# A change to a kernel

A Trainium2 kernel in Tile. Each change is traced through the code before it is run; then its result is given, and at the end why.

## The inputs

From the reference program:

~~~python
D_MODEL = 2048
BATCH = 1
SEQ = 256
DEPTH = 2
N_HEADS_MLA = 16
QK_NOPE_DIM = 128
QK_ROPE_DIM = 64
V_HEAD_DIM = 128
Q_LORA_RANK = 512
KV_LORA_RANK = 512
ROPE_THETA = 10000.0
Q_BLOCK = 128
LRU_WIDTH = D_MODEL
LRU_HEADS = 16
LRU_BLOCK = LRU_WIDTH // LRU_HEADS
CONV_WIDTH = 4
LRU_C = 8.0
D_FF = 4 * D_MODEL
PLE_DIM = 256
EPS = 1e-6
IN_SPLITS = (Q_LORA_RANK, KV_LORA_RANK + QK_ROPE_DIM, LRU_WIDTH, LRU_WIDTH, D_MODEL, D_MODEL)
D_IN = Q_LORA_RANK + KV_LORA_RANK + QK_ROPE_DIM + 2 * LRU_WIDTH + 2 * D_MODEL
kernel_name = 'hybrid_mla_rglru_gated_parallel'
_drawn_inputs = setup_inputs
def setup_inputs(seed: int = 0) -> dict:
    key = jax.random.key(seed)
    ks = jax.random.split(key, 26)
    f32 = jnp.float32
    def nrm(k, shape, fan_in):
        return jax.random.normal(k, shape, f32) * (fan_in ** -0.5)
    def gain(k, shape):
        return 1.0 + 0.02 * jax.random.normal(k, shape, f32)
    u = jax.random.uniform(ks[13], (DEPTH, LRU_WIDTH), f32, minval=0.9, maxval=0.999)
    a0 = u ** (1.0 / LRU_C)
    lru_lambda = jnp.log(a0) - jnp.log1p(-a0)
    return {
        'x': jax.random.normal(ks[0], (BATCH, SEQ, D_MODEL), f32),
        'p': jax.random.normal(ks[1], (DEPTH, BATCH, SEQ, PLE_DIM), f32),
        'positions': jnp.broadcast_to(jnp.arange(SEQ, dtype=jnp.int32)[None, :], (BATCH, SEQ)),
        'g_mix': gain(ks[2], (DEPTH, D_MODEL)),
        'w_in': nrm(ks[3], (DEPTH, D_MODEL, D_IN), D_MODEL),
        'g_q': gain(ks[4], (DEPTH, Q_LORA_RANK)),
        'w_qb': nrm(ks[5], (DEPTH, Q_LORA_RANK, N_HEADS_MLA * (QK_NOPE_DIM + QK_ROPE_DIM)), Q_LORA_RANK),
        'g_kv': gain(ks[6], (DEPTH, KV_LORA_RANK)),
        'w_kvb': nrm(ks[7], (DEPTH, KV_LORA_RANK, N_HEADS_MLA * (QK_NOPE_DIM + V_HEAD_DIM)), KV_LORA_RANK),
        'conv_w': nrm(ks[8], (DEPTH, CONV_WIDTH, LRU_WIDTH), CONV_WIDTH),
        'conv_b': 0.01 * jax.random.normal(ks[9], (DEPTH, LRU_WIDTH), f32),
        'w_a': nrm(ks[10], (DEPTH, LRU_HEADS, LRU_BLOCK, LRU_BLOCK), LRU_BLOCK),
        'b_a': 0.01 * jax.random.normal(ks[11], (DEPTH, LRU_WIDTH), f32),
        'w_x': nrm(ks[12], (DEPTH, LRU_HEADS, LRU_BLOCK, LRU_BLOCK), LRU_BLOCK),
        'b_x': 0.01 * jax.random.normal(ks[14], (DEPTH, LRU_WIDTH), f32),
        'lru_lambda': lru_lambda,
        'w_out': nrm(ks[15], (DEPTH, D_MODEL, D_MODEL), D_MODEL),
        'g_mlp': gain(ks[16], (DEPTH, D_MODEL)),
        'w_up': nrm(ks[17], (DEPTH, D_MODEL, D_FF), D_MODEL),
        'w_down': nrm(ks[18], (DEPTH, D_FF, D_MODEL), D_FF),
        'g_ple': gain(ks[19], (DEPTH, D_MODEL)),
        'w_ple_gate': nrm(ks[20], (DEPTH, D_MODEL, D_MODEL), D_MODEL),
        'w_ple_proj': nrm(ks[21], (DEPTH, PLE_DIM, D_MODEL), PLE_DIM),
        'g_final': gain(ks[22], (D_MODEL,)),
    }
def setup_inputs(seed=0):
    import zlib
    import numpy as np
    out = dict(_drawn_inputs(seed))
    spreads = {}
    factors = {'g_mix': 5.135,
     'g_q': 8.0,
     'g_kv': 8.0,
     'conv_b': 3.309,
     'b_a': 8.0,
     'b_x': 8.0,
     'g_ple': 8.0,
     'g_final': 2.817}
    for name, (base, spread) in spreads.items():
        noise = np.random.default_rng([zlib.crc32(name.encode()), seed]).standard_normal(out[name].shape)
        drawn = base * np.exp(spread * noise) if base else spread * noise
        out[name] = __import__('jax').numpy.asarray(drawn.astype(out[name].dtype))
    for name, factor in factors.items():
        out[name] = (out[name] * factor).astype(out[name].dtype)
    return out
~~~

## The kernel

This version passes the check below. Parts that the changes do not touch are left out, as marked.

~~~python
import math
from collections import deque
from contextlib import ExitStack, nullcontext
from fractions import Fraction
import concourse.bass as bass
import concourse.tile as tile
from concourse import mybir
from concourse._compat import with_exitstack
from concourse.masks import make_causal_mask, make_identity
F32 = mybir.dt.float32
F32R = mybir.dt.float32r
I32 = mybir.dt.int32
AF = mybir.ActivationFunctionType
ALU = mybir.AluOpType
PSUM = bass.MemoryType.PSUM
P = 128
S = 256
D = 2048
KT = D // P
DEPTH = 2
HEADS = 16
GROUPS = HEADS // 2
D_FF = 8192
CHUNKS = D_FF // D
EPS = 1e-6
ROPE_HALF = 32
THETA = 10000.0
SCALE = 192.0 ** -0.5
NEG = -1.0e30
GELU_C = math.sqrt(2.0 / math.pi)
ROUND = 12582912.0
PC = {}
# ... lines 33 to 39 left out
NPC = _c
HALVES_PER_LAYER = 2 * (4 + 4 + 1 + GROUPS * 10 + 16 + CHUNKS * 32 + 18)
_PI = Fraction(
# ... lines 43 to 58 left out
def _centered(x):
    x = x - math.floor(x)
    return x - 1 if x > Fraction(1, 2) else x
@with_exitstack
def trunk_kernel(ctx: ExitStack, tc: tile.TileContext, xT, pT, pos, par, gfin, invf, wu, out, cfg):
    nc = tc.nc
    const = ctx.enter_context(tc.tile_pool(name="const", bufs=1))
    wraw = ctx.enter_context(tc.tile_pool(name="wraw", bufs=cfg.get("raw", 6)))
    wsp = ctx.enter_context(tc.tile_pool(name="wsp", bufs=cfg.get("sp", 3)))
    tmp = ctx.enter_context(tc.tile_pool(name="tmp", bufs=cfg.get("tmp", 6)))
    att = ctx.enter_context(tc.tile_pool(name="att", bufs=1))
    tiny = ctx.enter_context(tc.tile_pool(name="tiny", bufs=4))
    banks = {
        t: (ctx.enter_context(tc.tile_pool(name=f"ps_{t}", bufs=n, space=PSUM)), n)
        for t, n in (("mm", 3), ("s", 2), ("t", 1), ("o", 1), ("r", 1))
    }
    V, A, T, G = nc.vector, nc.scalar, nc.tensor, nc.gpsimd
    def f(ap):
        return ap.bitcast(F32)
# ... lines 78 to 80 left out
    LA, PD = cfg.get("la", 2), cfg.get("pd", 8)
    def load(h):
        t = wraw.tile([P, 1024], F32, tag="raw", name=f"raw{h}")
        nc.sync.dma_start(out=t, in_=wu[h])
        raws[h] = t
    def load_to(h):
        while nxt["dma"] <= min(h, n_halves - 1):
            load(nxt["dma"])
            nxt["dma"] += 1
    E = {"P": 0.0, "V": 0.0, "A": 0.0, "G": 0.0}
    LATENCY = 0.12
    def split_half(h):
        load_to(h)
        src = raws.pop(h)
        hi = wsp.tile([P, 1024], F32R, tag="hi", name=f"hi{h}")
        lo = wsp.tile([P, 1024], F32R, tag="lo", name=f"lo{h}")
        A.activation(hi, src, AF.Copy)
        E["A"] = max(E["A"], E["P"]) + 0.95
        work(E["A"] + LATENCY - 0.3, E["A"])
        V.tensor_tensor(out=lo, in0=src, in1=f(hi), op=ALU.subtract)
        E["V"] = max(E["V"], E["A"] + LATENCY) + 1.14
        halves[h] = (hi, lo, E["V"] + LATENCY)
    jobs, done = [], {}
    WINDOW = cfg.get("window", 2600) / 1000.0
    STALL = cfg.get("stall", 1000) / 1000.0
    class Job:
        def __init__(self, keys, rank, deps, steps):
            self.keys, self.rank, self.deps, self.steps = keys, rank, deps, deque(steps)
            self.ready = E["P"]
        def start(self):
            if self.deps:
                if any(d not in done for d in self.deps):
                    return None
                self.ready = max([self.ready] + [done[d] for d in self.deps])
                self.deps = ()
            eng = self.steps[0][0]
            return max(E[eng], self.ready + LATENCY)
        def step(self, start):
            eng, cost, fn = self.steps.popleft()
            fn()
            E[eng] = self.ready = start + cost
            if not self.steps:
                jobs.remove(self)
                for k in self.keys:
                    done[k] = self.ready
        def force(self):
            for d in self.deps:
                for j in jobs:
                    if d in j.keys:
                        j.force()
                        break
            while self.steps:
                self.step(self.start())
    def later(key, *steps, deps=(), rank=1, also=()):
        job = Job((key, *also), rank, deps, steps)
        at = len(jobs)
        while at and jobs[at - 1].rank > rank:
            at -= 1
        jobs.insert(at, job)
    def need(key):
        if key not in done:
            next(j for j in jobs if key in j.keys).force()
        E["P"] = max(E["P"], done[key] + LATENCY)
    def work(until_v, until_a):
        until = {"V": until_v, "A": until_a, "G": until_v}
        while True:
            best = None
            for j in jobs:
                at = j.start()
                if at is None:
                    continue
                eng = j.steps[0][0]
                idle = at - E[eng]
                if at < until[eng] and (idle < 0.02 or at < E["P"] + STALL) and (best is None or idle < best[0] - 0.02):
                    best = (idle, at, j)
                    if idle < 0.02:
                        break
            if best is None:
                return
            best[2].step(best[1])
    def half():
        h = nxt["used"]
        nxt["used"] += 1
        while nxt["half"] <= min(h + min(LA, max(h - 1, 0)), n_halves - 1):
            split_half(nxt["half"])
            nxt["half"] += 1
        load_to(h + PD)
        work(E["P"] + WINDOW + 0.9, E["P"] + WINDOW)
        hi, lo, at = halves.pop(h)
        E["P"] = max(E["P"], at)
        return hi, lo
    def mm3(o, wh, wl, ah, al, start, stop):
        T.matmul(o, lhsT=wh, rhs=ah, start=start, stop=False)
        T.matmul(o, lhsT=wh, rhs=al, start=False, stop=False)
        T.matmul(o, lhsT=wl, rhs=ah, start=False, stop=stop)
        E["P"] += 0.328
    def mm_half(ps, act, s):
        hi, lo = half()
        for kk in range(8):
            k = 8 * s + kk
            need((act[1], k))
            c = slice(kk * P, (kk + 1) * P)
            both = act[0][:, k].rearrange("p a s -> p (a s)")
            if k == 15:
                T.matmul(ps[:, 0:S], lhsT=lo[:, c], rhs=act[0][:, k, 0, :], start=False, stop=False)
            T.matmul(ps, lhsT=hi[:, c], rhs=both, start=k == 0, stop=k == 15)
            if k < 15:
                T.matmul(ps[:, 0:S], lhsT=lo[:, c], rhs=act[0][:, k, 0, :], start=False, stop=False)
            E["P"] += 0.325
    readers = {}
    def bank(tag, name, key):
        pool, bufs = banks[tag]
        last = readers.setdefault(tag, [])
        if len(last) >= bufs:
            need(last[-bufs])
        last.append(key)
        return pool.tile([P, 512], F32, tag=tag, name=name)
    def mm_bank(name, key):
        return bank("mm", name, key)
    def mm_tile(name, key, act):
        ps = mm_bank(name, key)
        for i in range(2):
            mm_half(ps, act, i)
        return ps
    def mm_tiles(name, act, hooks=(), crossed=False):
        ps = []
        for i in range(4):
            t, s = (i % 2, i // 2) if crossed else (i // 2, i % 2)
            if s == 0:
                ps.append(mm_bank(f"{name}_{t}", (name, t)))
            mm_half(ps[t], act, s)
            if s == 1:
                yield t, ps[t]
            if i < len(hooks) and hooks[i] is not None:
                hooks[i]()
    def plus(o, ps):
        d = {}
        def copy():
            d["o"] = o()
            A.activation(d["o"], ps[:, S:512], AF.Copy)
        def add():
            V.tensor_tensor(out=d["o"], in0=ps[:, 0:S], in1=d["o"], op=ALU.add)
        return ("A", 0.27, copy), ("V", 0.36, add)
    def mm_pair(name, act, to, hooks=(), crossed=False):
        d = {}
        def part(t):
            if t == 0:
                d["t"] = to()
            return d["t"][:, t * S:(t + 1) * S]
        for t, ps in mm_tiles(name, act, hooks, crossed):
            later((name, t), *plus(lambda t=t: part(t), ps), deps=((name, 0),) if t else (), rank=-1)
        return d, ((name, 0), (name, 1))
    def dup(r, n=2):
        return r.unsqueeze(1).to_broadcast([P, n, S])
    def wide(t):
        return t.rearrange("p (a s) -> p a s", s=S)
    def t512(name):
        return tmp.tile([P, 512], F32, tag="t", name=name)
    def t256(name):
        return tmp.tile([P, S], F32, tag="h", bufs=cfg.get("tmp2", 3), name=name)
    x = const.tile([P, KT, S], F32, name="x")
    bufA, bufB = (const.tile([P, KT, 2, S], F32R, name=n) for n in ("bufA", "bufB"))
    parT = const.tile([P, DEPTH * NPC], F32, name="parT")
    gf = const.tile([P, KT], F32, name="gf")
    nc.sync.dma_start(out=parT, in_=par)
    nc.sync.dma_start(out=x[:, 0:2, :], in_=xT[:, 0:2, :])
    load_to(0)
    for c in (slice(2, 4), slice(4, 8), slice(8, 12), slice(12, 16)):
        nc.sync.dma_start(out=x[:, c, :], in_=xT[:, c, :])
        if c.start == 4:
            load_to(1)
    nc.sync.dma_start(out=gf, in_=gfin)
    def param(l, n, i=0, w=1):
        c, _ = PC[n]
        c += l * NPC + i
        return parT[:, c:c + w]
    ident = const.tile([P, P], F32, name="ident")
    make_identity(nc, ident)
    ones = const.tile([P, P], F32, name="ones")
    V.memset(ones, 1.0)
    power = const.tile([P, 4], F32, name="power")
    G.memset(power, -0.5)
    mask = const.tile([P, S], F32, name="mask")
    V.memset(mask[:, 0:P], 0.0)
    make_causal_mask(nc, mask[:, P:S], NEG)
    perm = const.tile([P, P], F32, name="perm")
    G.memset(perm, 0.0)
    for j in range(4):
        o = -32 if j % 2 == 0 else 32
        G.affine_select(
            out=perm[:, 32 * j:32 * j + 32], in_=perm[:, 32 * j:32 * j + 32],
            compare_op=ALU.not_equal, fill=-1.0 if j % 2 == 0 else 1.0,
            base=-32 * j + o, pattern=[[-1, 32]], channel_multiplier=1,
        )
    ropeC = const.tile([P, S], F32, name="ropeC")
    ropeS = const.tile([P, S], F32, name="ropeS")
    def rope_tables():
        fr = const.tile([P, 1], F32, name="invf")
        nc.sync.dma_start(out=fr, in_=invf)
        slots = []
        for n, tag in enumerate(("xch", "xcl", "vh", "vl")):
            w = att.tile([P, 512], F32, tag=tag, name=f"rope_w{n}")
            slots += [w[:, 0:S], w[:, S:512]]
# ... lines 284 to 286 left out
        def ts(*a, **kw):
            ops.append(("V", 0.21, lambda: V.tensor_scalar(*a, **kw)))
        def tt(*a, **kw):
            ops.append(("V", 0.35, lambda: V.tensor_tensor(*a, **kw)))
        def rounded(o, src, by):
            ts(out=o, in0=src, scalar1=by, scalar2=ROUND, op0=ALU.mult, op1=ALU.add)
            ts(out=o, in0=o, scalar1=ROUND, scalar2=None, op0=ALU.subtract)
        def less(o, src, kk, c):
            ops.append(("V", 0.35, lambda: V.scalar_tensor_tensor(out=o, in0=kk, scalar=-c, in1=src, op0=ALU.mult, op1=ALU.add)))
        ops.append(("V", 0.21, lambda: V.tensor_copy(ang, posi.bitcast(I32))))
        ts(out=ang, in0=ang, scalar1=fr, scalar2=None, op0=ALU.mult)
        rounded(p2, ang, 2.0 ** -20)
# ... lines 299 to 324 left out
        ts(out=k2, in0=k2, scalar1=-1.0, scalar2=math.pi / 2, op0=ALU.mult, op1=ALU.add)
        ops.append(("A", 1.0, lambda: A.activation(ropeS, k, AF.Sin)))
        ops.append(("A", 1.0, lambda: A.activation(ropeC, k2, AF.Sin)))
        later("rope", *ops, rank=1)
    cl = const.tile([P, DEPTH, 16], F32, name="cl")
    cl2 = const.tile([P, DEPTH, 16], F32, name="cl2")
    hba = const.tile([P, DEPTH, 16], F32, name="hba")
    hbx = const.tile([P, DEPTH, 16], F32, name="hbx")
    def lru_constants():
        work_ = t512("lru_c")
        used = [0]
        def t():
            used[0] += 2 * 16
            return work_[:, used[0] - 32:used[0]].rearrange("p (l n) -> p l n", l=DEPTH)
        def both(n):
            c = PC[n][0]
            return parT.rearrange("p (l n) -> p l n", l=DEPTH)[:, :, c:c + 16]
        lam = both("lam")
        neg, mx, ab, w, d, s, s2, acc = (t() for _ in range(8))
        ops = []
        def ts(out, in0, a, b=None, op0=ALU.mult, op1=ALU.add):
            kw = {} if b is None else {"op1": op1}
            ops.append(("V", 0.09, lambda: V.tensor_scalar(out=out, in0=in0, scalar1=a, scalar2=b, op0=op0, **kw)))
        def tt(out, in0, in1, op=ALU.mult):
            ops.append(("V", 0.1, lambda: V.tensor_tensor(out=out, in0=in0, in1=in1, op=op)))
        ts(hba, both("b_a"), 0.5)
        ts(hbx, both("b_x"), 0.5)
        ts(neg, lam, -1.0)
        ts(mx, neg, 0.0, op0=ALU.max)
        tt(ab, lam, neg, ALU.max)
        ops.append(("A", 0.2, lambda: A.activation(w, ab, AF.Exp, scale=-1.0)))
        ts(d, w, 2.0, op0=ALU.add)
        ops.append(("V", 0.3, lambda: V.reciprocal(ab, d)))
        tt(s, w, ab)
        tt(s2, s, s)
        ts(acc, s2, 1.0 / 17, 1.0 / 15)
        for n in (13, 11, 9, 7, 5, 3, 1):
            tt(acc, acc, s2)
            ts(acc, acc, 1.0 / n, op0=ALU.add)
        tt(acc, acc, s)
        ops.append(("V", 0.1, lambda: V.scalar_tensor_tensor(out=s2, in0=acc, scalar=2.0, in1=mx, op0=ALU.mult, op1=ALU.add)))
        ts(cl, s2, -4.0)
        ts(cl2, s2, -2.0)
        later("lru_c", *ops)
    class Norm:
        def __init__(self, name, n, parts=1, before=None):
            self.name, self.n, self.parts, self.before = name, n, parts, before
            self.acc, self.adds, self.extra = [None] * parts, [[] for _ in range(parts)], []
            self.tiles = {}
        def squares(self, key, src, i=0, deps=(), rank=1, last=False):
            self.adds[i].append(key)
            d = {}
            def square():
                if self.acc[i] is None:
                    d["sq"] = self.acc[i] = const.tile([P, 512], F32, tag="nacc", bufs=2, name=f"nacc_{self.name}_{i}")
                    d["first"] = True
                else:
                    d["sq"] = t512(f"sq_{self.name}")
                A.activation(d["sq"], src(), AF.Square)
            def add():
                if "first" not in d:
                    V.tensor_tensor(out=self.acc[i], in0=self.acc[i], in1=d["sq"], op=ALU.add)
            def fold():
                a = self.acc[i]
                V.tensor_tensor(out=a[:, 0:S], in0=a[:, 0:S], in1=a[:, S:512], op=ALU.add)
            later(key, ("A", 0.52, square), ("V", 0.6, add), deps=deps, rank=0 if last else rank)
            if last:
                later((self.name, "fold", i), ("V", 0.35, fold), deps=tuple(self.adds[i]), rank=0)
        def tile_squares(self, key, src, deps=(), rank=1):
            self.extra.append(key)
            def square():
                self.tiles[key] = t256(f"sq_{self.name}_{len(self.tiles)}")
                A.activation(self.tiles[key], src(), AF.Square)
            later(key, ("A", 0.3, square), deps=deps, rank=rank)
        def root(self, spread=True, where="r"):
            for i in range(self.parts):
                need((self.name, "fold", i))
            ms = bank(where, f"ms_{self.name}", (self.name, "y"))
            w = 2 * self.parts
            for i in range(self.parts):
                for j in range(2):
                    for n, key in enumerate([None] + self.extra):
                        if n:
                            need(key)
                        src = self.tiles[key] if n else self.acc[i]
                        T.matmul(
                            ms[:, 2 * i + j:2 * i + j + 1], lhsT=src[:, j * P:(j + 1) * P], rhs=ones[:, 0:1],
                            start=n == 0, stop=n == len(self.extra),
                        )
            E["P"] += 0.3 * w
            work = tiny.tile([P, 16], F32, tag="nt", bufs=2, name=f"nt_{self.name}")
            used = [0]
            def t():
                used[0] += w
                return work[:, used[0] - w:used[0]]
            v, y = t(), t()
            ops, src = [], ms[:, 0:w]
            def by_parts(o):
                return o.rearrange("p (n j) -> p n j", j=2)
            if self.before is not None:
                need((self.before.name, "y"))
                b, b2 = self.before.y, t()
                bb, bb2 = (o[:, 0:2].unsqueeze(1).to_broadcast([P, self.parts, 2]) for o in (b, b2))
                ops.append(("V", 0.07, lambda: V.tensor_tensor(out=b2[:, 0:2], in0=b, in1=b, op=ALU.mult)))
                ops.append(("V", 0.07, lambda: V.tensor_tensor(out=by_parts(v), in0=by_parts(ms[:, 0:w]), in1=bb2, op=ALU.mult)))
                src = v
            ops += [
                ("V", 0.07, lambda: V.tensor_scalar(out=v, in0=src, scalar1=1.0 / self.n, scalar2=EPS, op0=ALU.mult, op1=ALU.add)),
                ("G", 0.3 + 0.15 * w, lambda: G.tensor_tensor(out=y, in0=v, in1=power[:, 0:w], op=ALU.pow)),
            ]
            if self.before is not None:
                ops.append(("V", 0.07, lambda: V.tensor_tensor(out=by_parts(y), in0=by_parts(y), in1=bb, op=ALU.mult)))
            self.y = y
            def diagonals():
                self.dg = t512(f"dg_{self.name}")
                for i in range(w):
                    V.tensor_scalar(
                        out=self.dg[:, i * P:(i + 1) * P], in0=ident, scalar1=self.y[:, i:i + 1], scalar2=None, op0=ALU.mult,
                    )
            later((self.name, "y"), *ops, rank=-1)
            if spread:
                later((self.name, "dg"), ("V", 0.15 * w, diagonals), deps=((self.name, "y"),), rank=-1)
        def spread(self):
            need((self.name, "dg"))
            rb = bank("o", f"rb_{self.name}", (self.name, "R"))
            w = 2 * self.parts * P
            T.matmul(rb[:, 0:w], lhsT=ones, rhs=self.dg[:, 0:w], start=True, stop=True)
            E["P"] += 0.9 if w > S else 0.45
            def copy():
                if self.parts == 1:
                    self.R = const.tile([P, S], F32, tag="R", name=f"R_{self.name}")
                else:
                    self.R = t512(f"R_{self.name}")
                A.activation(self.R, rb[:, 0:w], AF.Copy)
            later((self.name, "R"), ("A", 0.3, copy), rank=0)
        def factor(self):
            return ((self.name, "R"),)
    def pair_of(buf, p):
        return buf[:, 2 * p:2 * p + 2, :].rearrange("p a s -> p (a s)")
    def parts(buf, p):
        return tuple(buf[:, 2 * p:2 * p + 2, w, :] for w in range(2))
    def x_split(pair, dst, l, gname, deps=(), rank=1):
        ts = [(param(l, gname, t), x[:, t, :], dst[0][:, t, 0, :], dst[0][:, t, 1, :]) for t in (2 * pair, 2 * pair + 1)]
        def high(t):
            g, src, h, lo = ts[t]
            A.activation(h, src, AF.Copy, scale=g)
        def low(t):
            g, src, h, lo = ts[t]
            V.scalar_tensor_tensor(out=lo, in0=src, scalar=g, in1=f(h), op0=ALU.mult, op1=ALU.subtract)
        for t in range(2):
            later((dst[1], 2 * pair + t), ("A", 0.4, lambda t=t: high(t)), ("V", 0.4, lambda t=t: low(t)), deps=deps[t:t + 1] if len(deps) > 1 else deps, rank=rank)
    PT = tuple(att.tile([P, 512], F32R, name=f"pt_{w}") for w in ("hi", "lo"))
    for w in PT:
        V.memset(f(w[:, 0:P]), 0.0)
    xbuf = att.tile([P, 2, 260], F32, name="xbuf")
    V.memset(xbuf[:, :, 0:4], 0.0)
    def split_steps(d, name, src, tag, cols=512):
        def high():
            d["src"] = src()
            for w in "hl":
                d[w] = att.tile([P, cols], F32R, name=f"{name}{w}", tag=f"{tag}{w}")
            A.activation(d["h"], d["src"], AF.Copy)
        def low():
            V.tensor_tensor(out=d["l"], in0=d["src"], in1=f(d["h"]), op=ALU.subtract)
        return ("A", 0.5 if cols > S else 0.3, high), ("V", 0.6 if cols > S else 0.35, low)
    def rotated(name, y, tag, where="r"):
        sw = bank(where, f"sw_{name}", ("rot", name))
        T.matmul(sw[:, 0:S], lhsT=perm, rhs=y, start=True, stop=True)
        d = {}
        def turn():
            t1, t2 = t256(f"t1_{name}"), t256(f"t2_{name}")
            V.tensor_tensor(out=t1, in0=y, in1=ropeC, op=ALU.mult)
            V.tensor_tensor(out=t2, in0=sw[:, 0:S], in1=ropeS, op=ALU.mult)
            V.tensor_tensor(out=t1, in0=t1, in1=t2, op=ALU.add)
            d["t"] = t1
        later(("rot", name), ("V", 1.1, turn), *split_steps(d, f"{tag}{name}", lambda: d["t"], tag, S), rank=0)
        return d
    BOUNDARY = {0: lambda n: (None, None, None, n.root), 1: lambda n: (None, None, n.spread)}
    def mixer(l, u, mg, norm):
        nl = Norm(f"c{l}", 512, 2, norm)
        raw, cn, late = {}, {}, []
        def dest(i, pr):
            raw[i, pr] = att.tile([P, 512], F32, tag="qk"[i] + "hl"[pr], name=f"raw{i}{pr}_{l}")
            return raw[i, pr]
# ... lines 509 to 518 left out
        def evac_kr():
            kr["y"] = att.tile([P, S], F32, tag="oT", name=f"ykr_{l}")
            return kr["y"]
# ... lines 522 to 526 left out
        def normed():
            def steps(i, pr):
                d = {}
                def scale():
                    if i not in cn:
                        cn[i] = tuple(att.tile([P, 4, S], F32R, name=f"c{i}{w}_{l}", tag=f"c{i}{w}") for w in ("hi", "lo"))
                    d["v"] = raw[i, pr]
                    for t in range(2):
                        V.scalar_tensor_tensor(
                            out=d["v"][:, t * S:(t + 1) * S], in0=d["v"][:, t * S:(t + 1) * S],
                            scalar=param(l, ("g_q", "g_kv")[i], 2 * pr + t), in1=nl.R[:, i * S:(i + 1) * S],
                            op0=ALU.mult, op1=ALU.mult,
                        )
                def high():
                    A.activation(pair_of(cn[i][0], pr), d["v"], AF.Copy)
                def low():
                    V.tensor_tensor(out=pair_of(cn[i][1], pr), in0=d["v"], in1=f(pair_of(cn[i][0], pr)), op=ALU.subtract)
                return ("V", 0.8, scale), ("A", 0.52, high), ("V", 0.6, low)
# ... lines 545 to 547 left out
        def rot_kr():
            need("rope")
            need(("kr", l))
            kr["rot"] = rotated(f"k{l}", kr["y"], "kr", "o")
        def spread():
            nl.spread()
            normed()
# ... lines 555 to 557 left out
    def group(l, g, u, mg, norm, cn, kr, first, rot_kr):
        nm = f"{l}_{g}"
# ... lines 560 to 562 left out
        def xb():
            V.tensor_tensor(out=xbuf[:, :, 4:260], in0=wide(d_x["t"]), in1=dup(norm.R), op=ALU.mult)
        def conv_first():
            t_["xc"] = att.tile([P, 512], F32, tag="xc", name=f"xc_{nm}")
            for t in range(2):
                A.activation(
                    t_["xc"][:, t * S:(t + 1) * S], xbuf[:, t, 4:260], AF.Identity,
                    bias=param(l, "conv_b", h0 + t), scale=param(l, "conv_w", 48 + h0 + t),
                )
        def conv(j):
            for t in range(2):
                c = t_["xc"][:, t * S:(t + 1) * S]
                V.scalar_tensor_tensor(
                    out=c, in0=xbuf[:, t, j + 1:j + 257], scalar=param(l, "conv_w", 16 * j + h0 + t), in1=c, op0=ALU.mult, op1=ALU.add,
                )
# ... lines 578 to 585 left out
        def y_evac():
            t_["y"] = att.tile([P, 512], F32, tag="gel", name=f"y_{nm}")
            V.tensor_tensor(out=wide(t_["y"]), in0=wide(d_y["t"]), in1=dup(norm.R), op=ALU.mult)
        def y_square():
            t_["y2"] = t512(f"y2_{nm}")
            A.activation(t_["y2"], t_["y"], AF.Square)
        def y_cube():
            y2 = t_["y2"]
            V.tensor_scalar(out=y2, in0=y2, scalar1=0.044715, scalar2=1.0, op0=ALU.mult, op1=ALU.add)
            V.tensor_tensor(out=y2, in0=y2, in1=t_["y"], op=ALU.mult)
        def y_tanh():
            A.activation(t_["y2"], t_["y2"], AF.Tanh, scale=GELU_C)
        def y_gelu():
            V.scalar_tensor_tensor(out=t_["y"], in0=t_["y2"], scalar=1.0, in1=t_["y"], op0=ALU.add, op1=ALU.mult)
# ... lines 600 to 603 left out
        )
        def gate_steps(d, name, c=slice(0, 512)):
            n = (c.stop - c.start) // S
            def evac():
                t_[name] = d["t"]
                V.tensor_tensor(out=wide(t_[name][:, c]), in0=wide(t_[name][:, c]), in1=dup(norm.R, n), op=ALU.mult)
            def tanh():
                A.activation(t_[name][:, c], t_[name][:, c], AF.Tanh, scale=0.5)
            return (("V", 0.6, evac), ("A", 0.52, tanh)) if n > 1 else (("V", 0.35, evac), ("A", 0.3, tanh))
        def rec_gated():
            V.scalar_tensor_tensor(out=t_["hh"], in0=t_["gr"], scalar=1.0, in1=t_["hh"], op0=ALU.add, op1=ALU.mult)
        def rec_gate(hooks=()):
            d_gr, k_gr = mm_pair(f"gr_{nm}", u, lambda: t512(f"gr_{nm}"), hooks)
            later(("gr", nm), *gate_steps(d_gr, "gr"), deps=norm.factor() + k_gr, rank=0)
            later(("recg", nm), ("V", 0.6, rec_gated), deps=(("gr", nm), ("rec", nm)))
        if g == 0:
            rec_gate()
        def rows(o, w, act, i):
            for k in range(4):
                need(("cn", l, i, k // 2))
                mm3(o, w[0][:, act(k)], w[1][:, act(k)], cn[i][0][:, k, :], cn[i][1][:, k, :], k == 0, k == 3)
# ... lines 625 to 630 left out
        hi, lo = half()
# ... lines 632 to 654 left out
        def q_rope():
            t_["yq"] = t256(f"yq_{nm}")
            A.activation(t_["yq"], ps_p[:, 0:S], AF.Copy)
# ... lines 658 to 665 left out
            def gates(t, ps_l, sl):
                if t == 0:
                    for n in ("tha", "thx", "ee"):
                        t_[n] = t512(f"{n}_{nm}")
                A.activation(t_["tha"][:, sl], ps_l[:, 0:S], AF.Tanh, bias=hba[:, l, h0 + t:h0 + t + 1], scale=0.5)
                A.activation(t_["thx"][:, sl], ps_l[:, S:512], AF.Tanh, bias=hbx[:, l, h0 + t:h0 + t + 1], scale=0.5)
            def decay(t, sl):
                c, c2 = cl[:, l, h0 + t:h0 + t + 1], cl2[:, l, h0 + t:h0 + t + 1]
                A.activation(t_["ee"][:, sl], t_["tha"][:, sl], AF.Exp, bias=c, scale=c)
                A.activation(t_["tha"][:, sl], t_["tha"][:, sl], AF.Tanh, bias=c2, scale=c2)
# ... lines 676 to 680 left out
        def rec_a():
            am1 = t_["ee"]
            t_["zz"] = t512(f"zz_{nm}")
            V.scalar_tensor_tensor(out=am1, in0=t_["ee"], scalar=1.0, in1=t_["tha"], op0=ALU.add, op1=ALU.mult)
            V.scalar_tensor_tensor(out=t_["zz"], in0=am1, scalar=2.0, in1=am1, op0=ALU.add, op1=ALU.mult)
        def rec_s():
            A.activation(t_["zz"], t_["zz"], AF.Sqrt, scale=-0.25)
        def rec_b():
            V.tensor_scalar(out=t_["ee"], in0=t_["ee"], scalar1=1.0, scalar2=None, op0=ALU.add)
            V.memset(wide(t_["ee"])[:, :, 0:1], 0.0)
            V.scalar_tensor_tensor(out=t_["thx"], in0=t_["thx"], scalar=1.0, in1=t_["xc"], op0=ALU.add, op1=ALU.mult)
        def rec_c():
            V.tensor_tensor(out=t_["thx"], in0=t_["thx"], in1=t_["zz"], op=ALU.mult)
            hh = t_["hh"] = att.tile([P, 512], F32, tag="rec", name=f"hh_{nm}")
            V.tensor_tensor_scan(out=hh, data0=t_["ee"], data1=t_["thx"], initial=0.0, op0=ALU.mult, op1=ALU.add)
        def rec_d():
            V.tensor_tensor(out=t_["hh"], in0=t_["hh"], in1=t_["y"], op=ALU.mult)
# ... lines 698 to 701 left out
        def rot_q():
            need(("qr", nm))
            t_["qr"] = rotated(f"q{nm}", t_["yq"], "qr")
        def scores(t):
# ... lines 706 to 719 left out
            def mask_max():
                w["sm"] = t512(f"sm{t}_{nm}")
                w["st"] = tiny.tile([P, 8], F32, tag="st", name=f"st{t}_{nm}")
                for n, c in enumerate(cols):
                    V.tensor_tensor_reduce(
                        out=w["sm"][:, c], in0=s[:, c], in1=mask[:, n * P:S], scale=1.0, scalar=-3.0e38,
                        op0=ALU.add, op1=ALU.max, accum_out=w["st"][:, n:n + 1],
                    )
                V.tensor_scalar(out=w["st"][:, 2:4], in0=w["st"][:, 0:2], scalar1=-SCALE, scalar2=None, op0=ALU.mult)
            def expo():
                e = t_["p", t] = att.tile([P, 384], F32, tag=f"p{t}", name=f"p{t}_{nm}")
                for n, c in enumerate(cols):
                    A.activation(e[:, c], w["sm"][:, c], AF.Exp, bias=w["st"][:, 2 + n:3 + n], scale=SCALE, accum_out=w["st"][:, 4 + n:5 + n])
            def scale():
                V.reciprocal(w["st"][:, 6:8], w["st"][:, 4:6])
                e = t_["p", t]
                for n, c in enumerate(cols):
                    V.tensor_scalar(out=e[:, c], in0=e[:, c], scalar1=w["st"][:, 6 + n:7 + n], scalar2=None, op0=ALU.mult)
            later(("p", t, nm), ("V", 0.75, mask_max), ("A", 0.65, expo), ("V", 0.5, scale), rank=-1)
        def turned(t):
            need(("p", t, nm))
            e = t_["p", t]
            pt = bank("t", f"pt{t}_{nm}", ("pt", t, nm))
            T.transpose(pt[:, 256:384], e[:, 256:384], ident)
            T.transpose(pt[:, 384:512], e[:, 0:128], ident)
            T.transpose(pt[:, 128:256], e[:, 128:256], ident)
            def high():
                A.activation(PT[0][:, P:512], pt[:, P:512], AF.Copy)
            def low():
                V.tensor_tensor(out=PT[1][:, P:512], in0=pt[:, P:512], in1=f(PT[0][:, P:512]), op=ALU.subtract)
            later(("pt", t, nm), ("A", 0.4, high), ("V", 0.5, low), rank=-2)
        def values(t):
# ... lines 752 to 758 left out
            def evac():
                if t == 0:
                    t_["oT"] = att.tile([P, 512], F32, tag="oT", name=f"oT_{nm}")
                A.activation(t_["oT"][:, t * S:(t + 1) * S], o[:, 0:S], AF.Copy)
            later(("o", t, nm), ("A", 0.27, evac), rank=-1)
        def values0():
            values(0)
            turned(1)
# ... lines 767 to 770 left out
        def merge_steps(t0, n):
            c = slice(t0 * S, (t0 + n) * S)
            cv, ca = (0.6, 0.52) if n > 1 else (0.35, 0.3)
            h, lo = (mg[0][:, h0 + t0:h0 + t0 + n, w, :] for w in range(2))
            def gated():
                V.scalar_tensor_tensor(out=t_["ga"][:, c], in0=t_["ga"][:, c], scalar=1.0, in1=t_["oT"][:, c], op0=ALU.add, op1=ALU.mult)
            def merged():
                V.scalar_tensor_tensor(out=t_["ga"][:, c], in0=t_["hh"][:, c], scalar=0.5, in1=t_["ga"][:, c], op0=ALU.mult, op1=ALU.add)
            def high():
                A.activation(h, wide(t_["ga"][:, c]), AF.Copy, scale=0.5)
            def low():
                V.scalar_tensor_tensor(out=lo, in0=wide(t_["ga"][:, c]), scalar=0.5, in1=f(h), op0=ALU.mult, op1=ALU.subtract)
            return ("V", cv, gated), ("V", cv, merged), ("A", ca, high), ("V", cv, low)
        deps = (("recg", nm), ("o", 0, nm), ("o", 1, nm))
        if g < GROUPS - 1:
            later(("ga", nm), *gate_steps(d_ga, "ga"), deps=norm.factor() + k_ga, rank=0)
            later((mg[1], h0), *merge_steps(0, 2), deps=deps + (("ga", nm),), also=((mg[1], h0 + 1),))
        else:
            for t in range(2):
                later(("ga", nm, t), *gate_steps(d_ga, "ga", slice(t * S, (t + 1) * S)), deps=norm.factor() + k_ga[t:t + 1], rank=-1)
                later((mg[1], h0 + t), *merge_steps(t, 1), deps=deps + (("ga", nm, t),), rank=-1)
        return () if g else late
    def residual(name, act, after):
        def add(ps, t):
            V.tensor_tensor(out=x[:, t, :], in0=ps[:, 0:S], in1=x[:, t, :], op=ALU.add)
            V.tensor_tensor(out=x[:, t, :], in0=ps[:, S:512], in1=x[:, t, :], op=ALU.add)
        for pr in range(8):
            keys = tuple((f"{name}_{pr}", t) for t in range(2))
            for t, ps in mm_tiles(f"{name}_{pr}", act, (), pr == 0):
                later(keys[t], ("V", 0.8, lambda ps=ps, t=2 * pr + t: add(ps, t)), rank=-1)
            if after is not None:
                after(pr, keys)
    def mlp(l, a, hid, norm, after):
        for c in range(CHUNKS):
            h_ = (hid, f"hid{l}_{c}")
            for pr in range(8):
                nm = f"{l}_{c}_{pr}"
                if c == CHUNKS - 1 and pr in (1, 5):
                    (ple_fetch, ple_rows)[pr // 5](l)
                d_u, k_u = mm_pair(f"up{nm}", a, lambda nm=nm: t512(f"upr{nm}"), BOUNDARY.get(8 * c + pr, lambda n: ())(norm), pr == 0)
                def steps(d, pr, nm):
                    h, lo = parts(hid, pr)
                    def evac():
                        V.scalar_tensor_tensor(out=wide(d["t"]), in0=wide(d["t"]), scalar=0.0, in1=dup(norm.R), op0=ALU.max, op1=ALU.mult)
                    def square():
                        d["sq"] = t512(f"ups{nm}")
                        A.activation(h, wide(d["t"]), AF.Square)
                        A.activation(d["sq"], d["t"], AF.Square)
                    def low():
                        V.tensor_tensor(out=lo, in0=wide(d["sq"]), in1=f(h), op=ALU.subtract)
                    return evac, square, low
                evac, square, low = steps(d_u, pr, nm)
                later(("up", nm), ("V", 0.6, evac), deps=norm.factor() + k_u, rank=0)
                later((h_[1], 2 * pr), ("A", 1.04, square), ("V", 0.6, low), deps=(("up", nm),), also=((h_[1], 2 * pr + 1),))
            residual(f"down{l}_{c}", h_, after if c == CHUNKS - 1 else None)
    pe_in = {}
    def ple_fetch(l):
        pe_in["raw"] = att.tile([P, 512], F32, tag="oT", name=f"praw{l}")
        nc.sync.dma_start(out=wide(pe_in["raw"]), in_=pT[l])
    def ple_rows(l):
        later(("pe", l), *split_steps(pe_in, f"pe{l}", lambda: pe_in["raw"], "k"), rank=2)
    def ple(l, a, norm, after, hooks, by_tile=None):
        need(("pe", l))
        ph, pl = (pe_in[w].rearrange("p (a s) -> p a s", s=S) for w in "hl")
        for pr in range(8):
            nm = f"{l}_{pr}"
            if pr % 2 == 0:
                hi, lo = half()
                pps = []
                for e in range(2):
                    pp = bank("s" if pr % 4 == 0 else "to"[e], f"pp{nm}_{e}", ("pg", f"{l}_{pr + e}"))
                    for t in range(2):
                        for k in range(2):
                            c = slice((4 * k + 2 * e + t) * P, (4 * k + 2 * e + t + 1) * P)
                            mm3(pp[:, t * S:(t + 1) * S], hi[:, c], lo[:, c], ph[:, k, :], pl[:, k, :], k == 0, k == 1)
                    pps.append(pp)
            def steps(d, pp, xs):
                def scale():
                    V.tensor_tensor(out=wide(d["t"]), in0=wide(d["t"]), in1=dup(norm.R, d["t"].shape[1] // S), op=ALU.mult)
                def tanh():
                    A.activation(d["t"], d["t"], AF.Tanh, scale=0.5)
                def mul():
                    V.scalar_tensor_tensor(out=d["t"], in0=d["t"], scalar=1.0, in1=pp, op0=ALU.add, op1=ALU.mult)
                def add():
                    V.scalar_tensor_tensor(out=xs, in0=d["t"], scalar=0.5, in1=xs, op0=ALU.mult, op1=ALU.add)
                return scale, tanh, mul, add
            if pr == 7:
                keys = tuple(("pg", nm, t) for t in range(2))
                for t in range(2):
                    ps = mm_tile(f"pg{nm}_{t}", ("pg1", nm, t), a)
                    d = {}
                    def part(d, t):
                        d["t"] = t256(f"pgt{nm}_{t}")
                        return d["t"]
                    scale, tanh, mul, add = steps(d, pps[1][:, t * S:(t + 1) * S], x[:, 14 + t, :])
                    later(("pg1", nm, t), *plus(lambda d=d, t=t: part(d, t), ps), rank=-3)
                    later(
                        keys[t], ("V", 0.35, scale), ("A", 0.3, tanh), ("V", 0.35, mul), ("V", 0.35, add),
                        deps=(("pg1", nm, t),), rank=-3, also=(("pg", nm),) if t else (),
                    )
                    if by_tile is not None:
                        by_tile(t, keys[t])
                if by_tile is None:
                    after(pr, keys)
            else:
                hook = BOUNDARY[pr](norm) if pr < 2 else hooks(pr)
                d, keys = mm_pair(f"pg{nm}", a, lambda nm=nm: t512(f"pgt{nm}"), hook, pr == 0)
                scale, tanh, mul, add = steps(d, pps[pr % 2], pair_of(x, pr))
                later(
                    ("pg", nm), ("V", 0.6, scale), ("A", 0.52, tanh), ("V", 0.6, mul), ("V", 0.6, add),
                    deps=norm.factor() + keys,
                )
                after(pr, (("pg", nm),))
    def main():
        def follow(dst, l, gname, norm):
            def after(pr, keys):
                x_split(pr, dst, l, gname, deps=keys, rank=0 if pr == 7 else 1)
                norm.squares((norm.name, "sq", pr), lambda: pair_of(x, pr), deps=keys, last=pr == 7)
            return after
        n_mix = Norm("mix0", D)
        u = (bufA, "u_mix0")
        for pr in range(8):
            x_split(pr, u, 0, "g_mix", rank=0)
        for pr in range(8):
            n_mix.squares(("mix0", "sq", pr), lambda pr=pr: pair_of(x, pr), last=pr == 7)
        for t in range(2):
            next(j for j in jobs if (u[1], t) in j.keys).force()
        for l in range(DEPTH):
            a, b = (bufA, bufB) if l % 2 == 0 else (bufB, bufA)
            last = l == DEPTH - 1
            mg = (b, f"mg{l}")
            mixer(l, u, mg, n_mix)
            n_mlp, n_ple, n_mix = Norm(f"mlp{l}", D), Norm(f"ple{l}", D), Norm(f"mix{l + 1}", D)
            u = (a, f"u_mlp{l}")
            residual(f"out{l}", mg, follow(u, l, "g_mlp", n_mlp))
            v = (a, f"u_ple{l}")
            mlp(l, u, b, n_mlp, follow(v, l, "g_ple", n_ple))
            u = (b, f"u_mix{l + 1}")
            if last:
                ple(l, v, n_ple, finish, lambda pr: (None, None, None, lambda: [turn_rows(p) for p in range(pr - 1 if pr > 2 else 0, pr)]), last_tile)
            else:
                ple(l, v, n_ple, follow(u, l + 1, "g_mix", n_mix), lambda pr: ())
        final()
    rows_ = {}
    fin = Norm("fin", D)
    def finish(pr, keys):
        fin.squares(("fin", "sq", pr), lambda: pair_of(x, pr), deps=keys, last=pr == 6)
        def gained():
            xg = rows_["xg", pr] = t512(f"xg{pr}")
            for t in range(2):
                A.activation(xg[:, t * S:(t + 1) * S], x[:, 2 * pr + t, :], AF.Copy, scale=gf[:, 2 * pr + t:2 * pr + t + 1])
        later(("xg", pr), ("A", 0.8, gained), deps=keys)
    def last_tile(t, key):
        fin.tile_squares(("fin", "tile", t), lambda: x[:, 14 + t, :], deps=(key,), rank=-3)
        if t == 0:
            rows_["xg", 7] = t512("xg7")
        def gained():
            A.activation(rows_["xg", 7][:, t * S:(t + 1) * S], x[:, 14 + t, :], AF.Copy, scale=gf[:, 14 + t:15 + t])
        later(("xg", 7, t), ("A", 0.4, gained), deps=(key,), rank=-2)
        if t == 0:
            turn_rows(6)
    def turn(pt, at, xg, t):
        for j in range(2):
            T.transpose(pt[:, at + j * P:at + (j + 1) * P], xg[:, t * S + j * P:t * S + (j + 1) * P], ident)
    def rows_tile(j, hf, q):
        if (j, hf) not in rows_:
            rows_[j, hf] = att.tile([P, 1024], F32, tag=("c0hi", "c0lo", "c1hi", "c1lo")[2 * hf + j], name=f"rows{j}{hf}")
        return rows_[j, hf][:, q * S:(q + 1) * S]
    def turn_rows(pr):
        need(("xg", pr))
        pt = bank("r", f"xt{pr}", ("rows", pr))
        for t in range(2):
            turn(pt, t * S, rows_["xg", pr], t)
        def copy():
            hf, q = divmod(pr, 4)
            for j in range(2):
                A.activation(
                    rows_tile(j, hf, q).rearrange("p (t c) -> p t c", t=2),
                    pt.rearrange("p (t j c) -> p j t c", t=2, j=2)[:, j], AF.Copy,
                )
        later(("rows", pr), ("A", 0.6, copy))
    def final():
        for t in range(2):
            need(("xg", 7, t))
            pt = bank("ro"[t], f"xt7{t}", ("rows", 7, t))
            turn(pt, 0, rows_["xg", 7], t)
            def copy(pt, t):
                for j in range(2):
                    o, i = rows_tile(j, 1, 3)[:, t * P:(t + 1) * P], pt[:, j * P:(j + 1) * P]
                    A.activation(o, i, AF.Copy)
            later(("rows", 7, t), ("A", 0.4, lambda pt=pt, t=t: copy(pt, t)), rank=-1)
            if t == 0:
                fin.root(False, "t")
        need((fin.name, "y"))
        for t in range(2):
            need(("rows", 7, t))
        for hf in range(2):
            for j in range(2):
                r, g = rows_[j, hf], fin.y[:, j:j + 1]
                if j == 0:
                    V.tensor_scalar(out=r, in0=r, scalar1=g, scalar2=None, op0=ALU.mult)
                else:
                    A.activation(r, r, AF.Copy, scale=g)
                nc.sync.dma_start(out=out[j, :, hf * 1024:(hf + 1) * 1024], in_=r)
    with tc.manual_schedule() if cfg.get("manual", True) else nullcontext():
        main()
def _features(v):
    import numpy as np
    return np.ascontiguousarray(v.reshape(-1, P).T)
def _blocks(w):
    k, c = w.shape
    return w.reshape(k // P, P, c // P, P).transpose(2, 1, 0, 3).reshape(c // P, P, k)
def _rows(w):
    k, c = w.shape
    return w.reshape(k // P, P, c).transpose(1, 0, 2).reshape(P, -1)
def _weight_halves(a):
    import numpy as np
    out = np.empty((DEPTH * HALVES_PER_LAYER, P, 1024), np.float32)
    n = [0]
    def put(w):
        out[n[0]] = w
        n[0] += 1
    def blocks(w, crossed=False):
        order = [(t, s) for t in range(len(w)) for s in range(2)]
        if crossed:
            order[0:4] = [(t, s) for s in range(2) for t in range(2)]
        for t, s in order:
            put(w[t][:, 1024 * s:1024 * (s + 1)])
    for l in range(DEPTH):
# ... lines 1000 to 1008 left out
        for g in range(GROUPS):
            h = slice(2 * g, 2 * g + 2)
            blocks(xb[h])
            blocks(yb[h])
# ... lines 1013 to 1033 left out
CFG = {}
def kernel(**inputs):
# ... lines 1036 to 1046 left out
    )
    half = np.arange(ROPE_HALF, dtype=np.float64)
    invf = (THETA ** (-half * (2.0 / (2 * ROPE_HALF)))).astype(np.float32)
    arrays = {
        "xT": np.ascontiguousarray(a["x"].reshape(S, KT, P).transpose(2, 1, 0)),
# ... lines 1052 to 1055 left out
        "invf": np.tile(invf, 4).reshape(P, 1),
# ... lines 1057 to 1059 left out
    args = [
        nc.dram_tensor(n, v.shape, mybir.dt.from_np(v.dtype), kind="ExternalInput").ap()
        for n, v in arrays.items()
    ]
    o = nc.dram_tensor("y", (2, P, D), F32, kind="ExternalOutput").ap()
# ... lines 1065 to 1069 left out
~~~

## The check

Each version is built for the chip and then run in the instruction-level simulator with its race detector on. The run must end, and the outputs must be finite and agree with the reference within bounds. A version can fail by a data race, a semaphore race, a deadlock, NaN or inf, wrong values, a read of memory that it has not written, or a refusal by the build. The simulator fills memory that was never written with NaN and refuses most reads of bytes that still belong to an earlier tile. Tile gives a tile its slot at its first write; tiles of one tag take their slots in the order in which the code first writes them, while other ready work may be reordered; a deadlock over slots is found when the kernel is built. The race detector takes semaphore waits and drains, with what follows from them, as order. Queue order serves between TensorE's matmuls and transposes, except in the row-tile case below; on another engine it does not order a compute instruction's write after an earlier compute instruction's read, whatever the distance. It also counts as data races, when nothing orders them, two engines on one PSUM bank and 32-partition quadrant, reads included; two matmuls from different row tiles of one tiling mode into one bank and quadrant; and two Pool instructions in which different Q7 cores both read or both write the same 16 partitions, the cores being counted from each operand's start partition. A wait on an engine's compute instruction covers its earlier compute instructions. Most reads of SBUF or PSUM bytes last written under another tensor's name are refused, padding included.

## Change 1, to the kernel above

~~~diff
--- before.py
+++ after.py
@@ -202,6 +202,14 @@
         for i in range(2):
             mm_half(ps, act, i)
         return ps
+    def mm_single(ps, act):
+        for s in range(2):
+            hi, lo = half()
+            for kk in range(8):
+                k = 8 * s + kk
+                need((act[1], k))
+                c = slice(kk * P, (kk + 1) * P)
+                mm3(ps[:, 0:S], hi[:, c], lo[:, c], act[0][:, k, 0, :], act[0][:, k, 1, :], k == 0, k == 15)
     def mm_tiles(name, act, hooks=(), crossed=False):
         ps = []
         for i in range(4):
@@ -259,7 +267,7 @@
     ones = const.tile([P, P], F32, name="ones")
     V.memset(ones, 1.0)
     power = const.tile([P, 4], F32, name="power")
-    G.memset(power, -0.5)
+    A.activation(power, ones[:, 0:4], AF.Copy, scale=-0.5)
     mask = const.tile([P, S], F32, name="mask")
     V.memset(mask[:, 0:P], 0.0)
     make_causal_mask(nc, mask[:, P:S], NEG)
@@ -390,15 +398,24 @@
             later(key, ("A", 0.52, square), ("V", 0.6, add), deps=deps, rank=0 if last else rank)
             if last:
                 later((self.name, "fold", i), ("V", 0.35, fold), deps=tuple(self.adds[i]), rank=0)
-        def tile_squares(self, key, src, deps=(), rank=1):
-            self.extra.append(key)
+        def tile_squares(self, key, src, deps=(), rank=1, last=False):
+            if last:
+                self.extra.append(key)
+            def add():
+                V.tensor_tensor(out=self.acc[0][:, 0:S], in0=self.acc[0][:, 0:S], in1=self.tiles[key], op=ALU.add)
             def square():
                 self.tiles[key] = t256(f"sq_{self.name}_{len(self.tiles)}")
                 A.activation(self.tiles[key], src(), AF.Square)
-            later(key, ("A", 0.3, square), deps=deps, rank=rank)
+            if last:
+                later(key, ("A", 0.3, square), deps=deps, rank=rank)
+            else:
+                later(key, ("A", 0.3, square), ("V", 0.35, add), deps=deps + ((self.name, "fold", 0),), rank=rank)
+                self.adds[0].append(key)
         def root(self, spread=True, where="r"):
             for i in range(self.parts):
                 need((self.name, "fold", i))
+                for key in self.adds[i]:
+                    need(key)
             ms = bank(where, f"ms_{self.name}", (self.name, "y"))
             w = 2 * self.parts
             for i in range(self.parts):
@@ -857,17 +874,27 @@
             if pr == 7:
                 keys = tuple(("pg", nm, t) for t in range(2))
                 for t in range(2):
-                    ps = mm_tile(f"pg{nm}_{t}", ("pg1", nm, t), a)
+                    single = by_tile is not None and t == 1
+                    ps = mm_bank(f"pg{nm}_{t}", ("pg1", nm, t))
+                    if single:
+                        mm_single(ps, a)
+                    else:
+                        for i in range(2):
+                            mm_half(ps, a, i)
                     d = {}
                     def part(d, t):
                         d["t"] = t256(f"pgt{nm}_{t}")
                         return d["t"]
+                    def scaled(d, ps, t):
+                        V.tensor_tensor(out=part(d, t), in0=ps[:, 0:S], in1=norm.R, op=ALU.mult)
                     scale, tanh, mul, add = steps(d, pps[1][:, t * S:(t + 1) * S], x[:, 14 + t, :])
-                    later(("pg1", nm, t), *plus(lambda d=d, t=t: part(d, t), ps), rank=-3)
-                    later(
-                        keys[t], ("V", 0.35, scale), ("A", 0.3, tanh), ("V", 0.35, mul), ("V", 0.35, add),
-                        deps=(("pg1", nm, t),), rank=-3, also=(("pg", nm),) if t else (),
-                    )
+                    rest = ("A", 0.3, tanh), ("V", 0.35, mul), ("V", 0.35, add)
+                    if single:
+                        later(("pg1", nm, t), ("V", 0.35, lambda d=d, ps=ps, t=t: scaled(d, ps, t)), rank=-3)
+                    else:
+                        later(("pg1", nm, t), *plus(lambda d=d, t=t: part(d, t), ps), rank=-3)
+                        rest = (("V", 0.35, scale), *rest)
+                    later(keys[t], *rest, deps=(("pg1", nm, t),), rank=-3, also=(("pg", nm),) if t else ())
                     if by_tile is not None:
                         by_tile(t, keys[t])
                 if by_tile is None:
@@ -921,14 +948,12 @@
                 A.activation(xg[:, t * S:(t + 1) * S], x[:, 2 * pr + t, :], AF.Copy, scale=gf[:, 2 * pr + t:2 * pr + t + 1])
         later(("xg", pr), ("A", 0.8, gained), deps=keys)
     def last_tile(t, key):
-        fin.tile_squares(("fin", "tile", t), lambda: x[:, 14 + t, :], deps=(key,), rank=-3)
+        fin.tile_squares(("fin", "tile", t), lambda: x[:, 14 + t, :], deps=(key,), rank=-3, last=t == 1)
         if t == 0:
             rows_["xg", 7] = t512("xg7")
         def gained():
             A.activation(rows_["xg", 7][:, t * S:(t + 1) * S], x[:, 14 + t, :], AF.Copy, scale=gf[:, 14 + t:15 + t])
         later(("xg", 7, t), ("A", 0.4, gained), deps=(key,), rank=-2)
-        if t == 0:
-            turn_rows(6)
     def turn(pt, at, xg, t):
         for j in range(2):
             T.transpose(pt[:, at + j * P:at + (j + 1) * P], xg[:, t * S + j * P:t * S + (j + 1) * P], ident)
@@ -950,9 +975,10 @@
                 )
         later(("rows", pr), ("A", 0.6, copy))
     def final():
+        turn_rows(6)
         for t in range(2):
             need(("xg", 7, t))
-            pt = bank("ro"[t], f"xt7{t}", ("rows", 7, t))
+            pt = bank("s", f"xt7{t}", ("rows", 7, t))
             turn(pt, 0, rows_["xg", 7], t)
             def copy(pt, t):
                 for j in range(2):
@@ -962,8 +988,8 @@
             if t == 0:
                 fin.root(False, "t")
         need((fin.name, "y"))
-        for t in range(2):
-            need(("rows", 7, t))
+        for key in [("rows", pr) for pr in range(7)] + [("rows", 7, t) for t in range(2)]:
+            need(key)
         for hf in range(2):
             for j in range(2):
                 r, g = rows_[j, hf], fin.y[:, j:j + 1]
~~~

### Trace

1. The hunks in order.
 - `mm_single`: new matmul loop, four weight halves' worth of indexing reduced to two, writes `ps[:, 0:S]` of one "mm" bank.
 - `power`: written by ScalarE from `ones[:, 0:4]` instead of by a Pool memset.
 - `tile_squares`/`root`: tile 0 is added into `acc[0][:, 0:S]`, only tile 1 stays in `extra`; `root` needs every key of `adds`.
 - `ple`, `pr == 7`: `mm_tile` inlined; `single` for t = 1 of the last layer, with `scaled` reading PSUM directly; tag "h".
 - `last_tile`: `last=t == 1`, and `turn_rows(6)` removed.
 - `final`: `turn_rows(6)` first, `xt7` tiles moved from banks "r","o" to "s", and needs for all rows keys.

2. `mm_single` arithmetic. For s = 0, kk = 0, k = 0: `mm3` issues hi·ah with `start=True`, then hi·al and lo·ah. At k = 8 (s = 1, kk = 0) all three accumulate. At k = 15 the last one carries `stop=True`. The old path computed hi·[ah|al] into 512 columns and lo·ah into 0:256, then `plus` summed the two halves. Both give hi·ah + hi·al + lo·ah. The operands are F32R on both sides, of shapes [128,128] and [128,256], output 256 fp32 columns of one bank.

3. Are the other 256 columns of that bank read unwritten? `scaled` reads `ps[:, 0:S]` only, and `plus` is not queued for `single`. The first matmul has `start`; the Trainium skill (PSUM page) says that such a matmul clears the bank's bits and overwrites, so stale sums cannot enter. No other group is open in that bank. Closed.

4. Weight order: `mm_single` calls `half()` twice, as two `mm_half` calls did, so `nxt["used"]` advances by 2 and each hi/lo pair is the same block. With LA = 2, halves h to h+2 are split, three slots of `wsp`, unchanged.

5. `power`: `V.memset(ones, 1.0)` precedes the ScalarE copy, whose scale gives -0.5 in all [128,4] elements. The reader is `G.tensor_tensor(... in1=power[:, 0:w] ...)` with w at most 4. The writer uses the tile's own name, and Tile generates the V→A and A→G waits from access history. The removed Pool memset carried no explicit wait with it.

6. `tile_squares` for t = 0. Deps are `(key,)` plus `("fin","fold",0)`. The fold job is queued in `finish(6, ...)` through `last=pr == 6`, before `pr == 7` starts. Could the fold wait on tile 0, giving a scheduling cycle? Its deps are `tuple(self.adds[i])`, taken at queue time: squares 0 to 6. The tile key is appended later. No cycle.

7. Does the add hit the right columns? Fold leaves the sum of the seven pairs in `a[:, 0:S]`; the add puts tile 14's square onto these 256 columns. Tile 15's square is the sole `extra`. `root` runs, for j = 0 and 1, n = 0 on `acc[0]` with start and n = 1 on tile 1 with stop, since `len(self.extra)` is 1. Total: 14 + 1 + 1 tiles, the full 2048 features. The new loop `for key in self.adds[i]: need(key)` makes tile 0's add be emitted before these matmuls. Without it the dependency could be missed; with it, it is read after write on `acc`.
 For all other norms the fold already depended on those keys, so the new needs return at once.

8. In-place add on the Vector queue: fold wrote the same bytes that the add reads and writes, so Tile's wait is on the fold instruction, which covers fold's earlier read too. The square is ScalarE to V, a cross-engine wait.

9. "h" slots, three of them. The new tiles are pgt0, sq0, pgt1, sq1, in that order or with sq0 after pgt1. The fourth needs the first one's slot, pgt0. Its last reader is the t = 0 `add` step, emitted before `("pg", nm, 0)` is done. sq0 depends on that key directly; sq1 could come earlier only if the t = 1 job ran ahead, and even then sq0 would be the fourth tile and still follow the `add`. A sq1 emitted before pgt0's `add` would need keys[1] to finish ahead of keys[0]; that order is left unproved by the ranks, but at that point only pgt0, pgt1 and sq1 are live, three tiles. Closes.
 The holding time of sq0 shrinks from the root matmul to the V add.

10. `scaled`: one PSUM input, `norm.R` [128,256] in SBUF, output from `part`, [128,256]. Does `norm.R` exist by then without `norm.factor()` in the deps? `spread` takes bank "o" with key `(norm.name, "R")`; at pr = 2 a `pp` tile takes bank "o" (count 1), and `need(last[-1])` forces the R copy. So R exists long before pr = 7. `d["t"]` is set in `scaled`, and `rest` (tanh, mul, add) depends on `("pg1", nm, 1)`. R is applied once: t = 1 omits `scale`, t = 0 prepends it.
 For layer 0 `by_tile` is None, so both tiles take the old path.

11. Closures: `scaled` and `part` get d, ps and t as arguments; nm stays at 7 after the loop. `scale, tanh, mul, add` are put into tuples immediately. No late binding fault.

12. Late `turn_rows(6)`. The hooks at pr = 2 to 6 turn rows 0-1, 2, 3, 4, 5. Row 6 is now turned in `final`, so xg6 keeps one of six "t" slots longer. Tiles first written afterwards: at most sq_fin for pair 6 and xg7. If xg7 (rank -2) is written before xg6 (rank 1), then forcing xg6 in `final` needs one slot while xg7 and perhaps sq6 and pgt6 are live, four of six. No slot waits on an instruction emitted after its taker.

13. Bank "r" for xt6: `need(("rows", 5))` precedes. Bank "s", two tiles: the last readers are `("pg", "1_4")` and `("pg", "1_5")`, from pr = 4. t = 0 needs the first, t = 1 the second; both tiles have then had their last read emitted. `fin.root(False, "t")` needs `("pg", "1_6")`. Bank "o" is left with pair 7's `pp`, read by its `mul`. PSUM remains 3+2+1+1+1 = 8 banks.

14. Transposes into xt7: columns 0:128 and 128:256 written, and the copy reads exactly these. `xg7[:, t*S:...]` for t is written by the job `("xg", 7, t)`, needed just before. The output tiles: row 6 fills quarter 2 of half 1, tiles 14 and 15 fill the two 128-column parts of quarter 3. The final need list contains rows 0-6 and 7's two parts, so every copy is emitted before the in-place scaling by `fin.y` and the store. Closed.

15. Nothing was found that fails. The riskiest new access is the add into the folded `acc`, read soon after by TensorE; it is closed by `deps + ((self.name, "fold", 0),)` and by `need(key)` over `self.adds[i]`. The left-out lines do not bear on the changed parts, apart from `_weight_halves`, whose order is still consumed in the same count. The forecast is a pass.

Verdict before the run: it passes the check (chance of passing: 92 in 100).

### Result

The version passed the check.

## Why change 1 passed

A near version read memory that it had not written, or went out of bounds:

~~~text
RuntimeError: Attempt to read data for sbuf tensor rows01_27843 (id: 3810) accessed memory that's potentially conflicting with
  - c1hi_1_14760 (line 549, id: 2027)
~~~

From that version to this one:

~~~diff
--- before.py
+++ after.py
@@ -989,6 +989,6 @@
                 fin.root(False, "t")
         need((fin.name, "y"))
-        for t in range(2):
-            need(("rows", 7, t))
+        for key in [("rows", pr) for pr in range(7)] + [("rows", 7, t) for t in range(2)]:
+            need(key)
         for hf in range(2):
             for j in range(2):
~~~

The easiest place to break is row 6's copy. `final` now calls `turn_rows(6)`, which only queues the `("rows", 6)` job with `later`. No `half()` follows in `final`, so `work` does not run again, and only a `need` can emit that job.

In the earlier kernel the first `xt7` tile took `"ro"[t]`, that is bank "r" with one buffer. `bank` therefore ran `need(last[-bufs])`, which forced `("rows", 6)`. The change moves both `xt7` tiles to "s", where the forced keys are `("pg", "1_4")` and `("pg", "1_5")`, and this hidden force is lost. `fin.root(False, "t")` forces `("pg", "1_6")`, which does not help either. Rows 0 to 5 are still forced through bank "r", each by the next row's tile.

The new loop `[("rows", pr) for pr in range(7)]` replaces the lost force. The near version needed only `("rows", 7, t)`. Row 6 has hf = 1 and q = 2, so columns 512:768 of `rows01`, tag "c1hi", were unwritten when the final scaling read `r`. The message names `rows01` against `c1hi_1`, the earlier tile of that tag. The rule comes from the check: most reads of bytes last written under another tensor's name are refused.

On a chip. No chip run of this version is shown, and a pass in the simulator leaves that open.

The trace in hindsight. Step 14 decided it: "The final need list contains rows 0-6 and 7's two parts, so every copy is emitted before the in-place scaling". Step 13 listed the keys that bank "s" forces but did not record that leaving bank "r" removed the force on row 6, and step 15 named the `acc` add as riskiest instead.

Step 1 is false in "four weight halves' worth of indexing reduced to two": `mm_tile` used two halves and `mm_single` uses two, as step 4 says.

Step 7's remark on all other norms rests partly on left-out `mixer` lines. The pass settles the doubts over the "h" and "t" slots for the build and the simulator.

To carry over. When a tile moves to another PSUM bank tag in a scheduler where taking a bank forces the previous reader's job, list the jobs that the old tag forced and find the line that now forces each before its result is read.
